# A change to a kernel

A Trainium2 kernel in raw Bass. Each change is traced through the code before it is run; then its result is given, and at the end why.

## The inputs

From the reference program:

~~~python
D_MODEL = 1024
BATCH = 1
SEQ = 128
DEPTH = 2
DEC_BATCH = 1
DEC_SEQ = 512
PAST_LEN = 128
GRID_W = 64
N_MIXERS = 2
N_ATTN_LAYERS = (DEPTH + 1) // 2
N_SSM_LAYERS = DEPTH // 2
N_HEADS = 16
N_KV_HEADS = 4
HEAD_DIM = 64
Q_WIDTH = N_HEADS * HEAD_DIM
KV_WIDTH = N_KV_HEADS * HEAD_DIM
WINDOW = 128
BLOCK = 128
ROPE_BASE = 10000.0
SSM_WIDTH = D_MODEL
SSM_GROUP = 16
N_GROUPS = SSM_WIDTH // SSM_GROUP
STATE = 64
SSM_CHUNK = 128
D_FF = -(-8 * D_MODEL // (3 * 256)) * 256
DN_ALPHA = (2 * DEPTH) ** 0.25
DN_BETA = (8 * DEPTH) ** -0.25
LN_EPS = 1e-5
NEG_INF = -1e30
kernel_name = "hybrid_swa_s5_diffusion_step"
~~~

The reference program's inputs, by name, type and shape:

~~~text
x_prompt: float32 [1, 128, 1024]
x_sample: float32 [1, 512, 1024]
cache_k: float32 [1, 1, 128, 4, 64]
cache_v: float32 [1, 1, 128, 4, 64]
state_ssm_re: float32 [1, 1, 2, 64, 64]
state_ssm_im: float32 [1, 1, 2, 64, 64]
c: float32 [1, 1024]
c_ctx: float32 [1024]
w_ada: float32 [2, 1024, 6144]
b_ada: float32 [2, 6144]
ln_g: float32 [2, 2, 1024]
ln_b: float32 [2, 2, 1024]
w_qkv: float32 [1, 1024, 1536]
w_o: float32 [1, 1024, 1024]
attn_sink: float32 [1, 16]
ssm_w_in: float32 [1, 1024, 1024]
ssm_lam_re: float32 [1, 2, 64, 64]
ssm_lam_im: float32 [1, 2, 64, 64]
ssm_log_dt: float32 [1, 2, 64]
ssm_b_re: float32 [1, 2, 64, 64, 16]
ssm_b_im: float32 [1, 2, 64, 64, 16]
ssm_c_re: float32 [1, 2, 64, 16, 64]
ssm_c_im: float32 [1, 2, 64, 16, 64]
ssm_d: float32 [1, 1024]
ssm_w_glu: float32 [1, 1024, 2048]
ssm_w_out: float32 [1, 1024, 1024]
ffn_w1: float32 [2, 1024, 2816]
ffn_w3: float32 [2, 1024, 2816]
ffn_w2: float32 [2, 2816, 1024]
~~~

## The kernel

This version passes the check below. Parts that the changes do not touch are left out, as marked.

~~~python
from contextlib import ExitStack, nullcontext
import numpy as np
import concourse.bass as bass
from concourse import mybir
ACT = mybir.ActivationFunctionType
ALU = mybir.AluOpType
F32 = mybir.dt.float32
F32R = mybir.dt.float32r
P = 128
D = 1024
KT = D // P
CTX = 128
LAT = 512
TOK = CTX + LAT
HALF = TOK // 2
# ... lines 16 to 18 left out
HD = 64
GROUPS = 64
GCH = 16
STATE = 64
CHUNK = 8
NCHUNK = TOK // CHUNK
CCH = CTX // CHUNK
LCH = LAT // CHUNK
# ... lines 27 to 30 left out
SLOTS = 4
MODQ = 6 * KT
QUAD = P // SLOTS
PHASES = [(0, 8), (8, 8), (16, 6)]
assert sum(_n for _, _n in PHASES) * P == FF
# ... lines 36 to 41 left out
BASE, COUNT = {}, {}
# ... lines 43 to 47 left out
ADA = 2 * MODQ
ADA_FIRST, ADA_SECOND = 2 * KT, MODQ + 2 * KT
ADA_SECOND_AT, ADA_THIRD_AT = BASE["wo"] + SLOTS, BASE["glu"] + SLOTS
# ... lines 51 to 69 left out
def host_constants():
# ... lines 71 to 82 left out
    for p in range(P):
        axis, half, f = (p % HD) // 32, (p % 32) // 16, p % 16
# ... lines 85 to 92 left out
    def link(self, ins):
        self.n += 1
        ins.then_inc(self.sem, 1)
        self.eng.wait_ge(self.sem, self.value())
# ... lines 97 to 101 left out
def hybrid_step(nc, I, O):
    ctx = ExitStack()
    with ctx:
# ... lines 105 to 109 left out
        def place(name, shape, dt=F32, at=None):
            size = int(np.prod(shape[1:])) * 4
            size = (size + 31) // 32 * 32
            where = top[0] if at is None else at
            t = nc.alloc_sbuf_tensor_at(name, shape, dt, offset=where)
            if at is None:
                top[0] += size
            return t, where + size
        def sb(name, shape, dt=F32):
            return place(name, shape, dt)[0]
        X = sb("X", [P, KT, TOK])
        RAW = sb("RAW", [P, SLOTS, KT, P])
        WH = sb("WH", [P, SLOTS, KT, P], F32R)
        WL = sb("WL", [P, SLOTS, KT, P], F32R)
        IDENT = sb("IDENT", [P, P])
        MEANW = sb("MEANW", [P, P])
        ONE = sb("ONE", [P, 2])
        PV1 = sb("PV1", [P, P])
        PV2 = sb("PV2", [P, 56])
        MODS = sb("MODS", [P, 2, MODQ, 2])
        SC = sb("SC", [P, KT, QUAD])
        SUMS = sb("SUMS", [P, GCH])
        FOLD = sb("FOLD", [P, KT, 2])
        NS = sb("NS", [P, 6, 5])
        rows_at = top[0]
        ROWS = sb("ROWS", [P, SLOTS * P])
        mt_at = top[0]
        MT = sb("MT", [P, 2, 2, P])
# ... lines 138 to 144 stand in the diff
        HL, e = place("HL", [P, KT, TOK], F32R, at=e)
        GT, e = place("GT", [P, 2, TOK], at=e)
        HT, ffn_end = place("HT", [P, 2, TOK], at=e)
        ACC, e = place("ACC", [P, TOK], at=ffn_end - 4 * 4 * TOK)
        PIVOT, e = place("PIVOT", [P, TOK], at=e)
        SQA, _e = place("SQA", [P, 3, TOK], at=common_end + 12 * 4 * TOK)
        SQB, _e = place("SQB", [P, 3, TOK], at=xl_at + 4 * 4 * TOK)
        YT, e = place("YT", [P, 2, TOK], at=common_end + 2 * 4 * TOK)
        XM, e = place("XM", [P, 2, TOK], at=e)
        RSTD, e = place("RSTD", [P, TOK], at=e)
        RT, e = place("RT", [P, TOK], at=e)
        STD, ln_end = place("STD", [P, TOK], at=e)
        XN, e = place("XN", [P, 5, D], at=ln_end)
        SV, e = place("SV", [P, 2, P], at=e)
        ADA1, ada_end = place("ADA1", [P, SLOTS, 2, 4 * P], at=common_end)
# ... lines 160 to 170 left out
        S, e = place("S", [P, 8, 4 * P], at=e)
        PT, e = place("PT", [P, 4, 4, P], at=e)
        KN, _e = place("KN", [P, 2 * P], at=e - 4 * 2 * P)
# ... lines 174 to 181 left out
        Q1, _e = place("Q1", [P, CHUNK, 4, GCH], at=rows_at)
# ... lines 183 to 193 left out
        POW, e = place("POW", [P, 2, 9, GROUPS], at=bp_at)
# ... lines 195 to 204 left out
        SINH, e = place("SINH", [GROUPS, P], at=e)
        T1, e = place("T1", [GROUPS, P], at=e)
        T2, e = place("T2", [GROUPS, P], at=e)
        T3, e = place("T3", [GROUPS, P], at=e)
        GM, e = place("GM", [GROUPS, 6, 2, STATE], at=e)
        LDT, e = place("LDT", [GROUPS, 2], at=e)
        assert e <= bp_at
        LAM_DMAS, SSM_DMAS = 6, 12
        ENT, e = place("ENT", [P, 4, 2, 8, NCHUNK], at=xh_at)
# ... lines 214 to 227 stand in the diff
        assert e <= nc.sbuf_usable_end, (e, nc.sbuf_usable_end)
        B_SCR = nc.dram_tensor("b_scratch", (ITEMS, P, 8 * P), F32, kind="Internal").ap()
        C_SCR = nc.dram_tensor("c_scratch", (ITEMS, P, 8 * P), F32, kind="Internal").ap()
        M_SCR = nc.dram_tensor("m_scratch", (2, 2, SLOTS, MODQ * P), F32, kind="Internal").ap()
        K_SCR = nc.dram_tensor("k_scratch", (GROUPS, 2 * GCH, 15 * GCH), F32, kind="Internal").ap()
        U_SCR = nc.dram_tensor("u_scratch", (D, TOK), F32, kind="Internal").ap()
        GAIN, e = place("GAIN", [P, D], at=ffn_end)
        OFFSET, e = place("OFFSET", [P, D], at=e)
        OUTN, e = place("OUTN", [P, 5, D], at=e)
        assert e <= nc.sbuf_usable_end, (e, nc.sbuf_usable_end)
        PS = psum("PS", [P, 8, 512])
        PSF = PS[:, :, :].rearrange("p b n -> p (b n)")
        def halves(bank):
            return PS[:, bank:bank + 2, 0:HALF]
        def by_half(ap):
            return ap.rearrange("p (h t) -> p h t", h=2)
        ada_in = [sem(f"ada_in{g}") for g in range(3)]
        raw_in = [sem(f"raw_in{u}") for u in range(SLOTS)]
        hi_ready = sem("hi_ready")
        lo_ready = sem("lo_ready")
        pe_done = sem("pe_done")
        psum_free = sem("psum_free")
# ... lines 250 to 265 left out
        rows_read = sem("rows_read")
        rows_out = sem("rows_out")
# ... lines 268 to 270 left out
        mods_read = sem("mods_read")
        ada_done = sem("ada_done")
# ... lines 273 to 289 left out
        (lam_in, ssm_in, ssm_a, ssm_v, ssm_t, bb_ready, g_ready, kern_ps, ks_copied, ks_ready, bp_ready, bt_ps, bt_ready,
         inc_ps, inc_a, inc_v, scan_t, scan_done, ent_a, ent_v, y_ps, y_ready, yt_ps, fin_ps,
         fin_ready, fin_out, gelu_done, gelu_hi, gelu_lo) = [sem("s5_" + x) for x in (
# ... lines 293 to 299 left out
        toep_in = [sem(f"s5_toep_in{u}") for u in range(2)]
        cp_in = [sem(f"s5_cp_in{u}") for u in range(2)]
        pchain = Chain(nc.gpsimd, pool_chain)
        def loop(eng, trips):
            return eng.Fori(0, trips) if trips > 1 else nullcontext(0)
        def panel_parts(name, i, u):
# ... lines 306 to 316 left out
            if name.startswith("up"):
                layer, ph = int(name[2]), int(name[3])
                w = I["ffn_w1" if u % 2 == 0 else "ffn_w3"][layer].rearrange("(k p) n -> p k n", p=P)
                return [(full, w[:, :, bass.ds(PHASES[ph][0] * P + 256 * i + P * (u // 2), P)])]
            if name.startswith("down"):
                layer, ph = int(name[4]), int(name[5])
# ... lines 323 to 331 left out
        def load_turn(sp, name, i, first=False, after_ada=0):
            for u in range(SLOTS):
                n = BASE[name] + SLOTS * i + u
                if after_ada:
                    sp.wait_ge(ada_done, after_ada - SLOTS + 1 + u)
                elif not first:
                    sp.wait_ge(hi_ready, n - SLOTS + 1)
                    sp.wait_ge(lo_ready, n - SLOTS + 1)
# ... lines 340 to 351 left out
        def load_ada(sp, first, count, dense=None):
            layer, col = divmod(first, MODQ)
            w = I["w_ada"][layer].rearrange("(u k p) n -> u p k n", p=P, u=SLOTS)
            def body(i, peeled=False):
                for u in range(SLOTS):
                    if not peeled:
                        sp.wait_ge(ada_done, first + SLOTS * i + u - SLOTS + 1)
                    elif dense:
                        sp.wait_ge(hi_ready, dense - SLOTS + 1 + u)
                        sp.wait_ge(lo_ready, dense - SLOTS + 1 + u)
                    src = w[u][:, :, bass.ds(SLOTS * P * i + P * col, SLOTS * P)]
                    sp.dma_start(RAW[:, u].rearrange("p k m -> p (k m)").rearrange("p (k n) -> p k n", k=2), src
                                 ).then_inc(raw_in[u], 64)
            if dense is None:
                with sp.Fori(0, count // SLOTS) as i:
                    body(i)
            else:
                body(0, peeled=True)
                with sp.Fori(1, count // SLOTS) as i:
                    body(i)
        def split_hi(n, u, ada, first=False):
# ... lines 373 to 376 left out
        def split_lo(n, u):
            nc.vector.wait_ge(hi_ready, n + 1)
            nc.vector.tensor_tensor(WL[:, u], RAW[:, u], WH[:, u].bitcast(F32), ALU.subtract).then_inc(lo_ready, 1)
        def stage_loop(eng, name, body):
            trips = COUNT[name] // SLOTS
# ... lines 382 to 393 left out
        def pe_stage(pe, name, moving_h, moving_l, kt=KT, ready=None, count=0, paced=False):
# ... lines 395 to 404 left out
            def split_panel(n):
# ... lines 406 to 412 left out
                pe.wait_ge(hi_ready, n + 1)
                pe.wait_ge(lo_ready, n + 1)
# ... lines 415 to 465 left out
        def pe_ada(pe, group, bank):
            a = SLOTS * group
            before = 0 if a < ADA_FIRST else ADA_SECOND_AT if a < ADA_SECOND else ADA_THIRD_AT
            if group:
                pe.wait_ge(rows_read, group)
            for k in range(2):
                for u in range(SLOTS):
                    if k == 0 and 0 < group < GROUPS_IN[0]:
                        pe.wait_ge(ada_in[group - 1], 64 * SLOTS)
                    elif k == 0:
                        pe.wait_ge(raw_in[u], 64 * (group + 1) + 16 * before - (16 * ADA_APART if group else 0))
                    ins = nc.tensor.matmul(PS[QUAD * u:QUAD * u + QUAD, bank, :], SC[:, 2 * u + k, :],
                                           ADA_BUF[group if group < GROUPS_IN[0] else 0][:, u, k],
                                           start=(k == 0), stop=(k == 1))
                    if k == 1:
                        ins.then_inc(ada_done, 1)
        ADA_PARTS = [(0, 0, 2, 3, 0), (0, 2, 6, 7, 0), (1, 0, 2, 7, P), (1, 2, 6, 7, 0)]
        GROUPS_IN = [4, 12, 16, 24]
        def act_rows(group, bank):
            a = nc.scalar
            a.wait_ge(ada_done, SLOTS * group + SLOTS)
            if group > GROUPS_IN[0]:
                a.wait_ge(rows_out, 32 * (group - GROUPS_IN[0]))
            elif group:
# ... lines 490 to 502 stand in the diff
            n = (end - first) * KT
            for s in range(2):
                for u in range(SLOTS):
                    row = (2 * u + s) * n
                    g.dma_start(MT[row % P:row % P + n, part % 2, row // P], M_SCR[layer, s, u].rearrange("(q p) -> q p", p=P)
                                [first * KT:end * KT, :]).then_inc(mt_in, 16)
        def pe_first_mods(pe):
            def columns(group):
                pe.wait_ge(rows_read, group + 1)
                for q in range(SLOTS):
                    c = 2 * (SLOTS * group + q)
                    ins = nc.tensor.matmul(PS[:, 2, c:c + 2], ROWS[:, P * q:P * q + P], SUMS[:, 0:2],
                                           start=True, stop=True)
                ins.then_inc(rows_t, 1)
            for group in range(GROUPS_IN[0]):
# ... lines 518 to 521 left out
        def pe_mods(pe, part):
            layer, first, end, bank, c0 = ADA_PARTS[part]
            n = 2 * (end - first) * KT
            pe.wait_ge(mt_in, 16 * 2 * SLOTS * part)
            pe.wait_ge(rows_read, GROUPS_IN[max(part, 2)])
            folds = [(half, c) for half in range(n // 32) for c in range(0, P, n)]
            for half, c in folds:
                ins = nc.tensor.matmul(PS[:, bank, c0:c0 + n], MT[:, part % 2, half, :], IDENT[:, c:c + n],
                                       start=((half, c) == folds[0]), stop=((half, c) == folds[-1]))
            ins.then_inc(mods_ps, 1)
# ... lines 532 to 542 left out
        def pe_norm(pe, q):
            if q == 0:
                pe.wait_ge(ssm_a, 7)
            bank = 0 if q < 3 else 6
# ... lines 547 to 566 left out
        v_link = vchain.link
        def act_gated(name, func):
            base = BASE[name]
            def body(i, last):
                for c in range(2):
                    n = base + SLOTS * i + 2 * c
                    nc.scalar.wait_ge(pe_done, n + 1)
                    nc.scalar.activation(by_half(GT[:, c, :]), halves(4 * c), func).then_inc(silu_done, 1)
# ... lines 575 to 583 left out
        def dve_gated(name, pairs_before):
            base = BASE[name]
            def body(i, last):
                for c in range(2):
# ... lines 588 to 599 left out
                    one = bass.ds(2 * i + c, 1)
# ... lines 601 to 656 left out
        def dve_residual(name, layer, gate):
            base = BASE[name]
            v = nc.vector
            def body(i, last):
                for u in range(SLOTS):
# ... lines 662 to 664 left out
                    col = MODS[:, layer, bass.ds(gate * KT + SLOTS * i + u, 1), :].rearrange("p a s -> p (a s)")
                    for s, b, cols, where in stream_parts(layer == 1):
                        if layer == 0:
                            src, dst = PS[:, 2 * u + b, cols], tile[:, where]
                        else:
                            src = PS[:, 2 * u + b, 0:HALF].rearrange("p (t c) -> p t c", c=NCHUNK)[:, :, cols]
                            dst = tile[:, HALF * b:HALF * b + HALF].rearrange("p (t c) -> p t c", c=NCHUNK)[:, :, cols]
# ... lines 672 to 680 left out
        def dve_residual_norm(name, layer, gate, q):
# ... lines 682 to 684 left out
            def residual(k):
                v.wait_ge(pe_done, base + k + 1)
                col = MODS[:, layer, gate * KT + k, :]
                for s, b, cols, where in stream_parts(layer == 1):
                    if layer == 0:
                        src, dst = PS[:, 2 * (k % SLOTS) + b, cols], X[:, k, where]
                    else:
                        src = PS[:, 2 * (k % SLOTS) + b, 0:HALF].rearrange("p (t c) -> p t c", c=NCHUNK)[:, :, cols]
                        dst = X[:, k, HALF * b:HALF * b + HALF].rearrange("p (t c) -> p t c", c=NCHUNK)[:, :, cols]
# ... lines 694 to 769 left out
        def dve_mods(part):
            v = nc.vector
            layer, first, end, bank, c0 = ADA_PARTS[part]
# ... lines 773 to 797 left out
        def dve_norm(q):
            v = nc.vector
            bank = 0 if q < 3 else 6
# ... lines 801 to 841 left out
        def act_norm_shift(q, k):
            a = nc.scalar
            a.wait_ge(ln_y, KT * q + k + 1)
            src, dst = YT[:, k % 2, :], X[:, k, :]
            if q == 1:
                src, dst = src.rearrange("p (c t) -> p t c", t=CHUNK), perm_view(dst)
# ... lines 848 to 903 left out
        def dve_modulate(r, layer, shift, before):
# ... lines 905 to 908 left out
            for k in range(KT):
# ... lines 910 to 914 left out
                for s in range(2):
                    cols = slice(0, CTX) if s == 0 else slice(CTX, TOK)
                    src, dst = X[:, k, cols], XM[:, k % 2, cols]
# ... lines 918 to 941 left out
        def pe_attention_start(pe):
# ... lines 943 to 945 left out
            for bank in range(2):
                for b in range(2):
                    for d in range(2):
                        c0 = CTX + P * (2 * bank + b)
# ... lines 950 to 984 left out
        def queries(block, B):
            first = 0 if block is None else block * P + CTX
            return QKVT[:, 4 * B:4 * B + 4, bass.ds(first, P)]
        def attended(T, block, B, pair):
            first = 0 if block is None else block * P + CTX
# ... lines 990 to 994 left out
        def mask(block):
            first = 4 * P if block == 0 else 0
# ... lines 997 to 1077 left out
        def pe_scores(pe, t):
# ... lines 1079 to 1082 left out
            for j in range(2):
                for h in range(2):
                    if t:
                        pe.wait_ge(att_max, 4 * (t - 1) + 2 * j + h + 1)
                    rows = slice(HD * h, HD * h + HD)
# ... lines 1088 to 1092 left out
                for h in range(2 if block is not None else 0):
                    rows = slice(HD * h, HD * h + HD)
                    first = P * first_key(block)
                    nc.tensor.matmul(PS[:, 2 * j + h, P:P * kt], QR[rows, (t // 2) % 2, 2 * pair + j, :],
                                     KR[rows, B, first:first + P * (kt - 1)], start=True, stop=True).then_inc(att_s, 1)
        def pe_attention(pe):
            pe.wait_ge(att_kv, 5)
            pe_scores(pe, 0)
            for t, (block, B, pair) in enumerate(STEPS):
# ... lines 1102 to 1117 left out
                for k in range(kt):
                    val = VN[:, 0, :] if block is None else CV[:, :] if k == 0 else VN[:, first_key(block) + k, :]
                    for h in range(2):
                        c0 = P * B + HD * h
# ... lines 1122 to 1125 left out
        NB = GROUPS // 8
        FWD, BWD = slice(0, STATE), slice(STATE, P)
        def complex_mult(eng, chn, out_re, out_im, ar, ai, br, bi, t1, t2, minus_bi=None):
# ... lines 1129 to 1134 left out
        def pool_ssm_start(g):
            g.wait_ge(att_ol, len(STEPS))
            by_group = lambda a: a.rearrange("d g p -> g d p")
            g.dma_start(LAM[:, 0], by_group(I["ssm_lam_re"][0])).then_inc(lam_in, 16)
            g.dma_start(LAM[:, 1], by_group(I["ssm_lam_im"][0])).then_inc(lam_in, 16)
            g.dma_start(GM[:, 4], by_group(I["state_ssm_re"][0, 0])).then_inc(lam_in, 16)
            g.dma_start(GM[:, 5], by_group(I["state_ssm_im"][0, 0])).then_inc(lam_in, 16)
            for d in range(2):
                g.dma_start(LDT[:, d:d + 1], I["ssm_log_dt"][0, d].rearrange("(g a) -> g a", a=1)).then_inc(lam_in, 16)
            for r, nm in enumerate(("re", "im")):
                for d in range(2):
                    rows = slice(STATE * d, STATE * d + STATE)
                    g.dma_start(BB[rows, r], I["ssm_b_" + nm][0, d].rearrange("g p m -> p g m")).then_inc(ssm_in, 16)
# ... lines 1148 to 1152 left out
            for s in range(4):
                src = I["ssm_d"][0:1, :].rearrange("a (b g n) -> a b g n", g=4, n=GCH)[:, :, s, :]
                g.dma_start(DB[32 * s:32 * s + GCH], src.to_broadcast([GCH, ITEMS, GCH])).then_inc(ssm_in, 16)
# ... lines 1156 to 1176 left out
        def act_powers():
            a = nc.scalar
            a.wait_ge(ssm_v, 4)
            a.activation(POWX[0:64, :, 1:10, :], POW[0:64], ACT.Copy).then_inc(ssm_a, 1)
            a.activation(POWX[0:64, :, 0, :], POW[0:64, :, 0, :], ACT.Copy).then_inc(ssm_a, 1)
            a.activation(POWX[64:P, :, 0:9, :], POW[64:P][:, :, ::-1, :], ACT.Copy).then_inc(ssm_a, 1)
            a.activation(POWX[64:P, :, 9, :], POW[64:P, :, 0, :], ACT.Copy).then_inc(ssm_a, 1)
        def dve_discretise():
            v = nc.vector
            chn = vchain
            tt, ts = v.tensor_tensor, v.tensor_scalar
# ... lines 1188 to 1198 left out
            ts(ZI[:, :], ZI[:, :], 3.1415925, -3.1415925, ALU.min, ALU.max).then_inc(ssm_v, 1)
# ... lines 1200 to 1219 left out
        def dve_powers():
            v = nc.vector
            chn, ts = vchain, nc.vector.tensor_scalar
            v.wait_ge(ssm_a, 5)
            chn.link(v.memset(POW[:, 0, 0, :], 1.0))
            chn.link(v.memset(POW[:, 1, 0, :], 0.0))
            chn.link(v.tensor_copy(POW[:, :, 1, :], AC[:, 0:2, :]))
            for have in (1, 2, 4):
                pw = lambda r: POW[:, r, 1:have + 1, :]
                by = lambda r: POW[:, r, have:have + 1, :].to_broadcast([P, have, GROUPS])
                tmp = [PW1[:, 0:have * GROUPS].rearrange("p (k g) -> p k g", g=GROUPS),
                       PW2[:, 0:have * GROUPS].rearrange("p (k g) -> p k g", g=GROUPS)]
                out = lambda r: POW[:, r, have + 1:2 * have + 1, :]
                ins = complex_mult(v, chn, out(0), out(1), pw(0), pw(1), by(0), by(1), *tmp)
                if have < 4:
                    chn.link(ins)
                else:
# ... lines 1237 to 1245 stand in the diff
            chn.link(v.tensor_tensor(DB[:, :, :], DB[:, :, :], SUMS[:, :].unsqueeze(1).to_broadcast([P, ITEMS, GCH]), ALU.mult))
        def pool_inputs(g):
            g.wait_ge(ssm_in, 16 * SSM_DMAS)
            g.wait_ge(ssm_a, 5)
            coef = [AC[:, 2 + r, :].unsqueeze(2).to_broadcast([P, GROUPS, GCH]) for r in range(2)]
            pchain.link(g.tensor_tensor(BW1[:, :, :], BB[:, 0], coef[1], ALU.mult))
            pchain.link(g.tensor_tensor(BW2[:, :, :], BB[:, 1], coef[1], ALU.mult))
            pchain.link(g.tensor_tensor(BB[:, 0], BB[:, 0], coef[0], ALU.mult))
            pchain.link(g.tensor_tensor(BB[:, 0], BB[:, 0], BW2[:, :, :], ALU.subtract))
            pchain.link(g.tensor_tensor(BB[:, 1], BB[:, 1], coef[0], ALU.mult))
            g.tensor_tensor(BB[:, 1], BB[:, 1], BW1[:, :, :], ALU.add).then_inc(bb_ready, 1)
# ... lines 1257 to 1259 left out
        def pe_ssm_start(pe, u):
# ... lines 1261 to 1267 left out
            if u >= 2:
                pe.wait_ge(psum_free, BASE["wo"] + (8 if u == 3 else 4 + u))
                first = 6 if u == 3 else 2
# ... lines 1271 to 1275 left out
        def dve_kernels(b):
            v = nc.vector
            T, slot, half = b // 2, b % 2, slice(64 * (b % 2), 64 * (b % 2) + 64)
# ... lines 1279 to 1281 left out
            part = W1[:, :, :, :].rearrange("p g k n -> p k g n")
# ... lines 1283 to 1296 left out
        def dve_sums(b):
# ... lines 1298 to 1301 left out
            v.tensor_tensor(mid, mid, DB[:, b, :], ALU.add).then_inc(ks_ready, 1)
# ... lines 1303 to 1309 left out
        def pool_powers(g, b):
# ... lines 1311 to 1320 left out
            g.tensor_tensor(out[1], out[1], Q1[:, :, :, :], ALU.add).then_inc(bp_ready, 1)
# ... lines 1322 to 1338 left out
        def act_item(b, bank):
# ... lines 1340 to 1348 left out
            a.activation(KS[:, 0:7 * GCH], PS[:, bank, 0:7 * GCH], ACT.Copy).then_inc(ks_copied, 1)
            a.activation(KM[:, :], PS[:, bank, 7 * GCH:P], ACT.Copy).then_inc(ks_copied, 1)
            a.activation(KS[:, 7 * GCH:15 * GCH], PS[:, bank + 1, 0:P], ACT.Copy).then_inc(ks_copied, 1)
# ... lines 1352 to 1370 left out
        def scan_views():
            return [(FWD, slice(0, CCH), slice(1, 1 + CCH)), (FWD, slice(CCH, NCHUNK), slice(CCH + 2, CCH + 2 + LCH)),
                    (BWD, slice(0, CCH), slice(CCH, 0, -1)), (BWD, slice(CCH, NCHUNK), slice(CCH + 1 + LCH, CCH + 1, -1))]
        def entering_views():
            return [(FWD, slice(0, CCH), slice(0, CCH)), (FWD, slice(CCH, NCHUNK), slice(CCH + 1, CCH + 1 + LCH)),
                    (BWD, slice(0, CCH), slice(CCH - 1, None, -1)), (BWD, slice(CCH, NCHUNK), slice(CCH + LCH, CCH, -1))]
        def load_u8(eng, quarter):
            eng.wait_ge(u_out[quarter], 16 * 2)
            gs = slice(16 * quarter, 16 * quarter + 16)
            for t in range(CHUNK):
                eng.dma_start(U8[GCH * t:GCH * t + GCH, gs, :], U_SCR.rearrange("(g c) n -> c g n", c=GCH)
                              [:, gs, NCHUNK * t:NCHUNK * t + NCHUNK]).then_inc(u_in[quarter], 16)
        def load_bt(eng, T):
            eng.dma_start(BT_BUF[T % 5].rearrange("p (b g) r n -> p b (g r n)", b=2),
                          B_SCR[2 * T:2 * T + 2].rearrange("b p n -> p b n")).then_inc(bt_in[T], 16)
        def pool_ssm(g):
            g.wait_ge(xl_ready, 3 * KT)
            for T in range(2):
                load_bt(g, T)
            for m in range(KT):
                g.wait_ge(psum_free, BASE["win"] + m + 1)
# ... lines 1392 to 1404 stand in the diff
            if T >= 2:
                eng.wait_ge(y_ps, T - 1)
# ... lines 1407 to 1467 stand in the diff
            ins.then_inc(fin_ps, 1)
        def scan_inputs(engine, T, parts, done):
# ... lines 1470 to 1476 stand in the diff
                    ins = engine.tensor_copy(dst, src)
                ins.then_inc(done, 1)
        def entering(engine, T, parts, done):
# ... lines 1480 to 1561 stand in the diff
                v.wait_ge(gelu_hi, m + 1)
                v.tensor_tensor(XL[:, m, :], YIN[:, m, :], XH[:, m, :].bitcast(F32), ALU.subtract).then_inc(gelu_lo, 1)
        def XBANK(k):
            return 4 + 2 * (k % 2)
        def dve_out(v):
            v.wait_ge(ln_rs, 4)
            v.wait_ge(gains_in, 32)
            v_link(v.tensor_scalar(NS[:, 3, :], NS[:, 3, :], -0.5, None, ALU.mult))
            for b in range(5):
                v.wait_ge(out_t, b + 1)
                at = 1024 * (b % 4)
                v.scalar_tensor_tensor(out=OUTN[:, b, :], in0=PSF[:, at:at + D], scalar=NS[:, 0, b:b + 1], in1=GAIN[:, :],
                                       op0=ALU.subtract, op1=ALU.mult).then_inc(out_a, 1)
                v.wait_ge(out_a, b + 1)
                v.scalar_tensor_tensor(out=OUTN[:, b, :], in0=OUTN[:, b, :], scalar=NS[:, 3, b:b + 1], in1=OFFSET[:, :],
                                       op0=ALU.mult, op1=ALU.add).then_inc(out_v, 1)
        def out_pieces(b):
            pieces, i = [], P * b
            while i < P * b + P:
                t, c = divmod(i, NCHUNK)
                stop = min(P * b + P, i - c + (CCH if c < CCH else NCHUNK))
                dst, c0 = (O["y_prompt"], c) if c < CCH else (O["y_sample"], c - CCH)
# ... lines 1584 to 1587 left out
        def store_tokens(eng, half):
            for b in range(5):
                eng.wait_ge(out_v, b + 1)
                for rows, dst in out_pieces(b)[half::2]:
                    eng.dma_start(dst, OUTN[rows, b, :]).then_inc(out_dma, 16)
# ... lines 1593 to 1615 left out
        def _(sp):
            rows = [(0, 0, I["b_ada"].rearrange("l (q p) -> (l q) p", p=P)),
                    (0, 96, I["ln_g"].rearrange("l i (k p) -> (l i k) p", p=P)),
                    (1, 0, I["ln_b"].rearrange("l i (k p) -> (l i k) p", p=P)),
                    (1, 32, I["c_ctx"].rearrange("(k p) -> k p", p=P)),
                    (1, 40, I["c"].rearrange("b (k p) -> (b k) p", p=P)),
                    (1, 48, I["ssm_d"].rearrange("b (k p) -> (b k) p", p=P))]
            for t, r, src in rows:
                sp.dma_start(SV[r:r + src.shape[0], t, :], src).then_inc(small_in, 16)
            sp.dma_start(IDENT[:, :], I["k_ident"]).then_inc(const_in, 16)
            load_first_ada(sp)
            load_turn(sp, "qkv", 0, after_ada=SLOTS)
            load_turn(sp, "qkv", 1)
            load_turn(sp, "qkv", 2)
            load_turn(sp, "wo", 0)
            load_ada(sp, ADA_FIRST, MODQ - ADA_FIRST, dense=ADA_SECOND_AT)
            load_ada(sp, MODQ, ADA_SECOND - MODQ)
            load_turn(sp, "wo", 1, after_ada=ADA_SECOND)
# ... lines 1634 to 1641 stand in the diff
                    load_stage(sp, name)
            store_tokens(sp, 0)
            sp.wait_ge(out_dma, 16 * sum(len(out_pieces(b)) for b in range(5)))
            sp.wait_ge(kv_out, 32)
        @block.scalar
        def _(a):
            for b in range(5):
                src = I["x_prompt"][0] if b == 0 else I["x_sample"][0][P * (b - 1):P * b, :]
                a.dma_start(XN[:, b, :], src).then_inc(x_in, 16)
# ... lines 1651 to 1656 left out
            for k in range(KT):
                a.wait_ge(x_t, k + 1)
                a.activation(X[:, k, :], PSF[:, XBANK(k) * 512:XBANK(k) * 512 + TOK], ACT.Copy).then_inc(x_ready, 1)
# ... lines 1660 to 1665 left out
            a.dma_start(MASK[:, :], I["k_masks"]).then_inc(attn_in, 16)
            a.dma_start(ROPE[:, 0, :], I["k_rope"][0]).then_inc(attn_in, 16)
            a.dma_start(ROPE[:, 1, :], I["k_rope"][1]).then_inc(attn_in, 16)
            a.dma_start(CK[:, :], I["cache_k"][0, 0].rearrange("s h d -> s (h d)")).then_inc(attn_in, 16)
            a.dma_start(CV[:, :], I["cache_v"][0, 0].rearrange("s h d -> s (h d)")).then_inc(attn_in, 16)
            a.dma_start(SINK[:, :], I["attn_sink"][0:1, :].to_broadcast([P, HEADS])).then_inc(sink_in, 16)
# ... lines 1672 to 1694 left out
            last = 3
# ... lines 1696 to 1698 left out
        def _(v):
# ... lines 1700 to 1703 left out
            v.tensor_reduce(SUMS[:, :], IDENT[:, :].rearrange("p (u s) -> p s u", u=SLOTS)[:, 0:GCH, :],
                            mybir.AxisListType.X, ALU.add).then_inc(sums_ready, 1)
# ... lines 1706 to 1742 left out
            last = 3
# ... lines 1744 to 1813 left out
~~~

## The check

Each version is built for the chip and then run in the instruction-level simulator with its race detector on. The run must end, and the outputs must be finite and agree with the reference within bounds. A version can fail by a data race, a semaphore race, a deadlock, NaN or inf, wrong values, a read of memory that it has not written, or a refusal by the build. The simulator fills memory that was never written with NaN and refuses most reads of bytes that still belong to an earlier tile.

## Change 1, to the kernel above

~~~diff
--- before.py
+++ after.py
@@ -138,7 +138,8 @@
         XH = sb("XH", [P, KT, TOK], F32R)
         xl_at = top[0]
         XL = sb("XL", [P, KT, TOK], F32R)
-        AR, AI = sb("AR", [P, 2, GROUPS]), sb("AI", [P, 2, GROUPS])
+        HG = GROUPS // 2
+        ARI = sb("ARI", [P, 2, 2, 2, HG])
         H0, FINS = sb("H0", [P, 2, GROUPS]), sb("FINS", [P, 2, GROUPS])
         common_end = top[0]
         HH, e = place("HH", [P, KT, TOK], F32R, at=common_end)
@@ -214,14 +215,13 @@
         YIN, e = place("YIN", [P, KT, TOK], at=xl_at)
         BTX, _e = place("BTX", [P, 3, 8, 2, P], at=xh_at)
         U8, e = place("U8", [P, GROUPS, NCHUNK], at=common_end)
-        ST, st_end = place("ST", [P, TOK // CHUNK + 2, 2, GROUPS], at=common_end + 4 * KT * TOK)
+        ST, st_end = place("ST", [P, TOK // CHUNK + 2, 2, 2, HG], at=common_end + 4 * KT * TOK)
         BT, e = place("BT", [P, 2, 8, 2, P], at=st_end)
         UT, _e = place("UT", [P, SLOTS, TOK], at=e)
         CPL, e = place("CPL", [P, 2, 2, 2, 4, P], at=st_end)
         TOEP, e = place("TOEP", [P, 2, 8, P], at=e)
         YC, _e = place("YC", [NCHUNK, CHUNK, P], at=e)
-        SC1, e = place("SC1", [P, 2, 2, GROUPS], at=e)
-        SC2, e = place("SC2", [P, 2, 2, GROUPS], at=e)
+        SC1, e = place("SC1", [P, 2, 2, 2 * HG], at=e)
         BT_BUF = [BT[:, 0], BT[:, 1], BTX[:, 0], BTX[:, 1], BTX[:, 2]]
         assert xh_at + 4 * KT * TOK == xl_at
         FIN, e = place("FIN", [GROUPS, 2, P], at=e)
@@ -490,13 +490,19 @@
                 a.wait_ge(rows_t, group)
             a.activation(ROWS[:, :], PS[:, bank, :], ACT.Copy).then_inc(rows_read, 1)
         def pool_ada(part):
+            for group in range(GROUPS_IN[part - 1], GROUPS_IN[part]):
+                pool_rows(part, group)
+            pool_columns(part)
+        def pool_rows(part, group):
             g = nc.gpsimd
             layer, first, end, bank, c0 = ADA_PARTS[part]
-            for group in range(GROUPS_IN[part - 1], GROUPS_IN[part]):
-                g.wait_ge(rows_read, group + 1)
-                at = SLOTS * P * group - MODQ * P * layer
-                for s in range(2):
-                    g.dma_start(M_SCR[layer, s][:, at:at + SLOTS * P], ROWS[s:P:QUAD, :]).then_inc(rows_out, 16)
+            g.wait_ge(rows_read, group + 1)
+            at = SLOTS * P * group - MODQ * P * layer
+            for s in range(2):
+                g.dma_start(M_SCR[layer, s][:, at:at + SLOTS * P], ROWS[s:P:QUAD, :]).then_inc(rows_out, 16)
+        def pool_columns(part):
+            g = nc.gpsimd
+            layer, first, end, bank, c0 = ADA_PARTS[part]
             g.wait_ge(rows_out, 32 * (GROUPS_IN[part] - GROUPS_IN[0]))
             if part == 3:
                 g.wait_ge(mods_ps, 2)
@@ -1237,9 +1243,9 @@
                     ins.then_inc(ssm_v, 1)
             v.wait_ge(ssm_v, 4)
             for r in range(2):
-                chn.link(v.tensor_copy(AR[:, r, :], POW[:, 0, 8, :]))
-            chn.link(v.tensor_copy(AI[:, 0, :], POW[:, 1, 8, :]))
-            chn.link(ts(AI[:, 1, :], POW[:, 1, 8, :], -1.0, None, ALU.mult))
+                chn.link(v.tensor_copy(ARI[:, :, 0, r, :], POW[:, 0, 8, :].rearrange("p (h g) -> p h g", h=2)))
+            chn.link(v.tensor_copy(ARI[:, :, 1, 0, :], POW[:, 1, 8, :].rearrange("p (h g) -> p h g", h=2)))
+            chn.link(ts(ARI[:, :, 1, 1, :], POW[:, 1, 8, :].rearrange("p (h g) -> p h g", h=2), -1.0, None, ALU.mult))
             v.tensor_copy(H0[:, :, :], AC[:, 4:6, :]).then_inc(ssm_v, 1)
             v.wait_ge(ssm_v, 5)
             v.wait_ge(ssm_in, 16 * SSM_DMAS)
@@ -1392,13 +1398,19 @@
                 g.dma_start(U_SCR[P * m:P * m + P, :], UT[:, m % SLOTS, :]).then_inc(u_out[m // 2], 16)
                 if m % 2:
                     load_u8(g, m // 2)
-            pool_ada(3)
-            for T in range(POOL_TOEP, NB):
+            for kind, n in OUTPUT_ORDER:
+                if kind == "ada":
+                    pool_rows(3, GROUPS_IN[2] + n)
+                elif n + 2 < 6:
+                    load_toep(g, n + 2, range(4, CHUNK), toep_in[n % 2])
+                if (kind, n) == ("ada", 7):
+                    pool_columns(3)
+            for T in (6, 7):
                 load_toep(g, T, range(4, CHUNK), toep_in[T % 2])
             g.wait_ge(fin_ready, 1)
             for r, nm in enumerate(("new_re", "new_im")):
                 g.dma_start(O[nm][0, 0].rearrange("d g p -> g d p"), FIN[:, r, :].rearrange("g (d p) -> g d p", d=2)).then_inc(fin_out, 16)
-        POOL_TOEP = 3
+        POOL_TOEP = 2
         def sp_loads(T):
             return sum(9 if t < POOL_TOEP else 5 for t in range(T % 2, T + 1, 2))
         def load_toep(eng, T, shifts, loaded):
@@ -1407,61 +1419,93 @@
             for t in shifts:
                 src = K_SCR[8 * T:8 * T + 8, 0:GCH].rearrange("g m n -> m g n")[:, :, GCH * (7 - t):GCH * (7 - t) + P]
                 eng.dma_start(TOEP[GCH * t:GCH * t + GCH, T % 2, :, :], src).then_inc(loaded, 16)
-        def load_outputs_matrices(sp):
-            sp.wait_ge(inc_ps, NB)
-            for T in range(NB):
-                if T >= 2:
-                    sp.wait_ge(y_ps, T - 1)
-                sp.dma_start(CPL[:, T % 2].rearrange("p b r g n -> p b (r g n)"),
-                             C_SCR[2 * T:2 * T + 2].rearrange("b p n -> p b n")).then_inc(cp_in[T % 2], 16)
-                load_toep(sp, T, range(CHUNK if T < POOL_TOEP else 4), cp_in[T % 2])
+        def load_third(sp, n):
+            layer, col = divmod(ADA_SECOND + SLOTS * n, MODQ)
+            w = I["w_ada"][layer].rearrange("(u k p) n -> u p k n", p=P, u=SLOTS)
+            for u in range(SLOTS):
+                if n:
+                    sp.wait_ge(ada_done, ADA_SECOND + SLOTS * (n - 1) + u + 1)
+                else:
+                    sp.wait_ge(hi_ready, ADA_THIRD_AT - SLOTS + 1 + u)
+                    sp.wait_ge(lo_ready, ADA_THIRD_AT - SLOTS + 1 + u)
+                sp.dma_start(RAW[:, u].rearrange("p k m -> p (k m)").rearrange("p (k n) -> p k n", k=2),
+                             w[u][:, :, P * col:P * col + SLOTS * P]).then_inc(raw_in[u], 64)
+        def load_output_matrices(sp, T):
+            if T >= 2:
+                sp.wait_ge(y_ps, T - 1)
+            else:
+                sp.wait_ge(inc_ps, NB)
+            sp.dma_start(CPL[:, T % 2].rearrange("p b r g n -> p b (r g n)"),
+                         C_SCR[2 * T:2 * T + 2].rearrange("b p n -> p b n")).then_inc(cp_in[T % 2], 16)
+            load_toep(sp, T, range(CHUNK if T < POOL_TOEP else 4), cp_in[T % 2])
+        def sp_ssm(sp):
+            load_third(sp, 0)
+            load_output_matrices(sp, 0)
+            load_third(sp, 1)
+            load_output_matrices(sp, 1)
+            load_third(sp, 2)
+            load_third(sp, 3)
+            for T in range(2, 6):
+                load_output_matrices(sp, T)
+                if T + 2 < 8:
+                    load_third(sp, T + 2)
+            for T in range(6, NB):
+                load_output_matrices(sp, T)
+        OUTPUT_ORDER = [("ada", 0), ("ada", 1), ("ada", 2), ("y", 0), ("ada", 3), ("y", 1), ("ada", 4), ("y", 2), ("ada", 5),
+                        ("y", 3), ("ada", 6), ("ada", 7)] + [("y", T) for T in range(4, 8)]
+        def inputs_by(T):
+            return 2 * (T + 1) + 2 * max(T - 3, 0), 2 * min(T + 1, 4)
+        def pe_outputs(pe, T):
+            pe.wait_ge(cp_in[T % 2], 16 * sp_loads(T))
+            if T >= POOL_TOEP:
+                pe.wait_ge(toep_in[T % 2], 16 * 4 * sum(t >= POOL_TOEP for t in range(T % 2, T + 1, 2)))
+            pe.wait_ge(ent_a, entered_by(T)[0])
+            if T >= 4:
+                pe.wait_ge(ent_v, entered_by(T)[1])
+            if T >= 2:
+                pe.wait_ge(y_ready, T - 1)
+            for g in range(8):
+                out = PS[0:NCHUNK, 2 * (T % 2) + g // 4, P * (g % 4):P * (g % 4) + P]
+                nc.tensor.matmul(out, U8[:, 8 * T + g, :], TOEP[:, T % 2, g, :], start=True, stop=False)
+                for r in range(2):
+                    ins = nc.tensor.matmul(out, ENT[:, T % 4, r, g, :], CPL[:, T % 2, g // 4, r, g % 4, :], start=False, stop=(r == 1))
+            ins.then_inc(y_ps, 1)
+        def pe_output_transposes(pe, b):
+            pe.wait_ge(y_ready, b + 1)
+            if b:
+                pe.wait_ge(gelu_done, b)
+            for t in range(CHUNK):
+                ins = nc.tensor.transpose(PS[:, 4 + t // 4, NCHUNK * (t % 4):NCHUNK * (t % 4) + NCHUNK],
+                                          YC[:, t, :], IDENT[0:NCHUNK, 0:NCHUNK])
+            ins.then_inc(yt_ps, 1)
+        def entered_by(T):
+            return 4 * min(T + 1, 4) + 2 * max(T - 3, 0), 2 * max(T - 3, 0)
         def pe_ssm(pe):
             pe.wait_ge(psum_free, BASE["win"] + KT)
             for T in range(NB):
                 pe.wait_ge(u_in[T // 2], 16 * CHUNK)
                 pe.wait_ge(bt_in[T], 16)
                 if T >= 2:
-                    pe.wait_ge(inc_a, 2 * T - 2)
-                    pe.wait_ge(inc_v, 2 * T - 2)
+                    pe.wait_ge(inc_a, inputs_by(T - 2)[0])
+                    pe.wait_ge(inc_v, inputs_by(T - 2)[1])
                 for g in range(8):
                     for r in range(2):
                         c0 = 256 * (g % 2) + P * r
                         ins = nc.tensor.matmul(PS[:, 4 * (T % 2) + g // 2, c0:c0 + NCHUNK], BT_BUF[T % 5][:, g, r, :],
                                                U8[:, 8 * T + g, :], start=True, stop=True)
                 ins.then_inc(inc_ps, 1)
-            pe.wait_ge(inc_a, 2 * NB)
-            pe.wait_ge(inc_v, 2 * NB)
-            for group in range(GROUPS_IN[2], GROUPS_IN[3]):
-                pe_ada(pe, group, 7)
-            for T in range(NB + 1):
-                if T < NB:
-                    pe.wait_ge(cp_in[T % 2], 16 * sp_loads(T))
-                    if T >= POOL_TOEP:
-                        pe.wait_ge(toep_in[T % 2], 16 * 4 * sum(t >= POOL_TOEP for t in range(T % 2, T + 1, 2)))
-                    pe.wait_ge(ent_a, 2 * T + 2)
-                    pe.wait_ge(ent_v, 2 * T + 2)
-                    if T >= 2:
-                        pe.wait_ge(y_ready, T - 1)
-                    for g in range(8):
-                        out = PS[0:NCHUNK, 2 * (T % 2) + g // 4, P * (g % 4):P * (g % 4) + P]
-                        nc.tensor.matmul(out, U8[:, 8 * T + g, :], TOEP[:, T % 2, g, :], start=True, stop=False)
-                        for r in range(2):
-                            ins = nc.tensor.matmul(out, ENT[:, T % 4, r, g, :], CPL[:, T % 2, g // 4, r, g % 4, :], start=False, stop=(r == 1))
-                    ins.then_inc(y_ps, 1)
-                if T:
-                    b = T - 1
-                    if T == NB:
-                        pe.wait_ge(gelu_done, NB - 2)
-                        pe_mods(pe, 3)
-                        pe.wait_ge(mods_read, 4)
-                    pe.wait_ge(y_ready, b + 1)
-                    pe.wait_ge(rows_read, GROUPS_IN[3])
-                    if b >= 2:
-                        pe.wait_ge(gelu_done, b - 1)
-                    for t in range(CHUNK):
-                        ins = nc.tensor.transpose(PS[:, 4 + 2 * (b % 2) + t // 4, NCHUNK * (t % 4):NCHUNK * (t % 4) + NCHUNK],
-                                                  YC[:, t, :], IDENT[0:NCHUNK, 0:NCHUNK])
-                    ins.then_inc(yt_ps, 1)
+            pe.wait_ge(inc_a, inputs_by(NB - 1)[0])
+            pe.wait_ge(inc_v, inputs_by(NB - 1)[1])
+            for kind, n in OUTPUT_ORDER:
+                if kind == "ada":
+                    pe_ada(pe, GROUPS_IN[2] + n, 7)
+                else:
+                    pe_outputs(pe, n)
+                    if n:
+                        pe_output_transposes(pe, n - 1)
+            pe_mods(pe, 3)
+            pe_output_transposes(pe, NB - 1)
+            pe.wait_ge(mods_read, 4)
             pe.wait_ge(y_ready, NB)
             for r in range(2):
                 ins = nc.tensor.transpose(PS[0:GROUPS, 0, P * r:P * r + P], FINS[:, r, :], IDENT[:, :])
@@ -1470,7 +1514,7 @@
             engine.wait_ge(inc_ps, T + 1)
             for rows, chunks, slots in parts:
                 src = PS[rows, 4 * (T % 2):4 * (T % 2) + 4, :].rearrange("p b (g r c) -> p (b g) r c", g=2, r=2)[:, :, :, chunks]
-                dst = ST[rows, slots, :, 8 * T:8 * T + 8].rearrange("p c r g -> p g r c")
+                dst = ST[rows, slots, T // 4, :, 8 * (T % 4):8 * (T % 4) + 8].rearrange("p c r g -> p g r c")
                 if engine is nc.scalar:
                     ins = engine.activation(dst, src, ACT.Copy)
                 else:
@@ -1480,82 +1524,94 @@
             if T >= 4:
                 engine.wait_ge(y_ps, T - 3)
             for rows, chunks, slots in parts:
-                src = ST[rows, slots, :, 8 * T:8 * T + 8].rearrange("p c r g -> p r g c")
+                src = ST[rows, slots, T // 4, :, 8 * (T % 4):8 * (T % 4) + 8].rearrange("p c r g -> p r g c")
                 dst = ENT[rows, T % 4, :, :, chunks]
                 if engine is nc.scalar:
                     ins = engine.activation(dst, src, ACT.Copy)
                 else:
                     ins = engine.tensor_copy(dst, src)
                 ins.then_inc(done, 1)
+        ACT_ORDER = [("rows", 0), ("rows", 1), ("ent", 0), ("rows", 2), ("ent", 1), ("yc", 0), ("rows", 3), ("ent", 2), ("yc", 1),
+                     ("gelu", 0), ("rows", 4), ("ent", 3), ("yc", 2), ("gelu", 1), ("rows", 5), ("yc", 3), ("gelu", 2), ("rows", 6),
+                     ("rows", 7)] + [(kind, T + d) for T in range(4, NB) for kind, d in (("ent", 0), ("yc", 0), ("gelu", -1))] + [
+                     ("gelu", NB - 1)]
         def act_ssm():
             a = nc.scalar
             a.wait_ge(pe_done, BASE["win"] + KT)
             for T in range(2, 5):
                 load_bt(a, T)
             for T in range(NB):
-                scan_inputs(a, T, scan_views()[0:2], inc_a)
+                scan_inputs(a, T, scan_views()[0:2 if T < 4 else 4], inc_a)
                 if T < 3:
                     load_bt(a, T + 5)
             for group in range(GROUPS_IN[2], GROUPS_IN[3]):
                 act_rows(group, 7)
             a.wait_ge(scan_done, 1)
-            for T in range(4):
-                entering(a, T, entering_views()[0::2], ent_a)
-            for T in range(NB + 1):
-                if T < NB:
-                    a.wait_ge(y_ps, T + 1)
-                    if T:
-                        a.wait_ge(yt_ps, T)
+            for kind, n in ACT_ORDER:
+                if kind == "rows":
+                    act_rows(GROUPS_IN[2] + n, 7)
+                elif kind == "ent":
+                    if n in (0, 4):
+                        a.wait_ge(scan_done, 1 + n // 4)
+                    entering(a, n, entering_views() if n < 4 else entering_views()[0::2], ent_a)
+                elif kind == "yc":
+                    a.wait_ge(y_ps, n + 1)
+                    if n:
+                        a.wait_ge(yt_ps, n)
                     a.activation(YC[:, :].rearrange("c t (g n) -> c g t n", n=GCH),
-                                 PSF[0:NCHUNK, 1024 * (T % 2):1024 * (T % 2) + 1024].rearrange("c (g t n) -> c g t n", g=8, n=GCH),
+                                 PSF[0:NCHUNK, 1024 * (n % 2):1024 * (n % 2) + 1024].rearrange("c (g t n) -> c g t n", g=8, n=GCH),
                                  ACT.Copy).then_inc(y_ready, 1)
-                    if T + 4 < NB:
-                        entering(a, T + 4, entering_views()[0::2], ent_a)
-                if T:
-                    a.wait_ge(yt_ps, T)
-                    a.activation(by_half(YIN[:, T - 1, :]), halves(4 + 2 * ((T - 1) % 2)), ACT.Gelu_apprx_tanh).then_inc(gelu_done, 1)
+                else:
+                    a.wait_ge(yt_ps, n + 1)
+                    a.activation(by_half(YIN[:, n, :]), halves(4), ACT.Gelu_apprx_tanh).then_inc(gelu_done, 1)
             a.wait_ge(fin_ps, 1)
             a.activation(FIN[:, :, :].rearrange("g r n -> g (r n)"), PS[0:GROUPS, 0, 0:2 * P], ACT.Copy).then_inc(fin_ready, 1)
             a.wait_ge(y_ps, NB)
             for m in range(KT):
                 a.wait_ge(gelu_done, m + 1)
                 a.activation(XH[:, m, :], YIN[:, m, :], ACT.Copy).then_inc(gelu_hi, 1)
+        def scan_views_of(half):
+            both = ST[:, 0:2 * (CCH + 1), half].rearrange("p (a s) r g -> p a s (r g)", s=CCH + 1)
+            one = ST[:, :, half].rearrange("p s r g -> p s (r g)")
+            return both, one
+        def run(half, trips, first, n, count0):
+            v = nc.vector
+            both, one = scan_views_of(half)
+            with loop(v, trips) as i:
+                for u in range(16):
+                    c = count0 + 3 * 16 * i + 3 * u
+                    s = first + 16 * i + u
+                    if n == 2:
+                        last = both[:, :, bass.ds(s - 1, 1), :].rearrange("p a s n -> p (a s) n")
+                        now = both[:, :, bass.ds(s, 1), :].rearrange("p a s n -> p (a s) n")
+                    else:
+                        last, now = one[:, bass.ds(s - 1, 1)], one[:, bass.ds(s, 1)]
+                    t = SC1[:, 0:n]
+                    v.tensor_tensor(t, last.unsqueeze(2).to_broadcast([P, n, 2, 2 * HG]),
+                                    ARI[:, half].rearrange("p t r g -> p t (r g)").unsqueeze(1).to_broadcast([P, n, 2, 2 * HG]),
+                                    ALU.mult).then_inc(scan_t, 1)
+                    v.wait_ge(scan_t, c + 1)
+                    v.tensor_tensor(now, now, t[:, :, 0], ALU.add).then_inc(scan_t, 1)
+                    t = t.rearrange("p n t (r g) -> p n t r g", r=2)
+                    now = now.rearrange("p n (r g) -> p n r g", r=2)
+                    v.wait_ge(scan_t, c + 2)
+                    v.tensor_tensor(now, now, t[:, :, 1, ::-1, :], ALU.add).then_inc(scan_t, 1)
+                    v.wait_ge(scan_t, c + 3)
         def dve_ssm():
             v = nc.vector
-            v_link(v.memset(ST[:, 0, :, :], 0.0))
-            v_link(v.tensor_copy(ST[:, CCH + 1, :, :], H0[:, :, :]))
-            for T in range(NB):
+            v_link(v.memset(ST[:, 0], 0.0))
+            v_link(v.tensor_copy(ST[:, CCH + 1], H0[:, :, :].rearrange("p r (h g) -> p h r g", h=2)))
+            for T in range(4):
                 scan_inputs(v, T, scan_views()[2:4], inc_v)
-            v.wait_ge(inc_a, 2 * NB)
-            v.wait_ge(inc_v, 2 * NB)
-            both = ST[:, 0:2 * (CCH + 1)].rearrange("p (a s) r g -> p a s (r g)", s=CCH + 1)
-            def run(trips, first, n, count0):
-                with loop(v, trips) as i:
-                    for u in range(UN):
-                        c = count0 + 4 * UN * i + 4 * u
-                        s = first + UN * i + u
-                        if n == 2:
-                            last = both[:, :, bass.ds(s - 1, 1), :].rearrange("p a s (r g) -> p (a s) r g", r=2)
-                            now = both[:, :, bass.ds(s, 1), :].rearrange("p a s (r g) -> p (a s) r g", r=2)
-                        else:
-                            last, now = ST[:, bass.ds(s - 1, 1)], ST[:, bass.ds(s, 1)]
-                        shape = [P, n, 2, GROUPS]
-                        ar = AR[:, :, :].unsqueeze(1).to_broadcast(shape)
-                        ai = AI[:, :, :].unsqueeze(1).to_broadcast(shape)
-                        t1, t2 = SC1[:, 0:n], SC2[:, 0:n]
-                        v.tensor_tensor(t1, last, ar, ALU.mult).then_inc(scan_t, 1)
-                        v.tensor_tensor(t2[:, :, ::-1, :], last, ai, ALU.mult).then_inc(scan_t, 1)
-                        v.wait_ge(scan_t, c + 1)
-                        v.tensor_tensor(now, now, t1, ALU.add).then_inc(scan_t, 1)
-                        v.wait_ge(scan_t, c + 3)
-                        v.tensor_tensor(now, now, t2, ALU.add).then_inc(scan_t, 1)
-                        v.wait_ge(scan_t, c + 4)
-                return count0 + 4 * UN * trips
             UN = 16
-            c = run(CCH // UN, 1, 2, 0)
-            run((LCH - CCH) // UN, 2 * CCH + 2, 1, c)
-            v.tensor_copy(FINS[:, :, :], ST[:, CCH, :, :]).then_inc(scan_done, 1)
-            for T in range(NB):
+            for half in range(2):
+                v.wait_ge(inc_a, inputs_by(4 * half + 3)[0])
+                v.wait_ge(inc_v, inputs_by(4 * half + 3)[1])
+                c = 3 * LCH * half
+                run(half, CCH // UN, 1, 2, c)
+                run(half, (LCH - CCH) // UN, 2 * CCH + 2, 1, c + 3 * CCH)
+                v.tensor_copy(FINS[:, :, HG * half:HG * half + HG], ST[:, CCH, half]).then_inc(scan_done, 1)
+            for T in range(4, NB):
                 entering(v, T, entering_views()[1::2], ent_v)
             dve_mods(3)
             for m in range(KT):
@@ -1634,8 +1690,7 @@
             for name, _n in STAGES[2:]:
                 if name == "glu":
                     load_turn(sp, name, 0)
-                    load_ada(sp, ADA_SECOND, ADA - ADA_SECOND, dense=ADA_THIRD_AT)
-                    load_outputs_matrices(sp)
+                    sp_ssm(sp)
                     for i in range(1, COUNT[name] // SLOTS):
                         load_turn(sp, name, i, after_ada=ADA if i == 1 else 0)
                 else:
~~~

### Trace

1. Hunks in order.
 - AR and AI give way to `ARI [P,2,2,2,HG]`, HG = 32.
 - ST becomes `[P,82,2,2,HG]`, SC1 becomes `[P,2,2,64]`, SC2 goes, and FIN follows SC1.
 - `pool_ada` splits into `pool_rows` and `pool_columns` (rows_read, rows_out, M_SCR).
 - `dve_powers` fills ARI.
 - The Pool tail walks `OUTPUT_ORDER`, and POOL_TOEP goes 3 to 2 (toep_in).
 - SP gets `load_third`, `load_output_matrices` and `sp_ssm` (raw_in, cp_in).
 - PE gets `pe_outputs`, `pe_output_transposes` and an interleaved order (banks 0-3, 4-5, 7).
 - `scan_inputs` and `entering` index ST by half.
 - ACT gets `ACT_ORDER`.
 - DVE scans two halves with three ops a step (scan_t, scan_done).
 - The SP glu stage calls `sp_ssm`.

2. Space. AR plus AI was 2·2·64·4 = 1024 bytes, and ARI is 2·2·2·32·4 = 1024. ST keeps 82·128·4 bytes. SC1 keeps 1024 bytes and SC2's 1024 are freed. Nothing grows.
 Does SC1 fall on BT or UT while they are live? CPL is 16384 bytes, TOEP 8192 and YC 4096, so SC1 starts at st_end + 28672. BT is 16384 bytes and UT follows it with 4·640·4 = 10240, ending at st_end + 26624. There is no overlap.

3. Coefficients. Is every ARI element written before the scan? `ARI[:, :, 0, r, :]` for r = 0, 1 receives the real part, `ARI[:, :, 1, 0, :]` the imaginary part and `ARI[:, :, 1, 1, :]` its negation. All four (t, r) pairs in both halves are written, each through `chn.link`, on the engine that reads them later.
 The product with `last` gives t[0] = re·last, and t[1] = (im·last_re, −im·last_im). Adding `t[:, :, 1, ::-1, :]` puts −im·last_im in the real part and im·last_re in the imaginary part, which is a complex multiply.

4. Scan counts. `run(half, 1, 1, 2, c)` does 16 steps of 3 increments, 48 = 3·CCH. The next `run` has (64−16)/16 = 3 trips, 48 steps, 144 increments. A half totals 192 = 3·LCH, so half 1 starts at 192. The first step waits 1, 2, 3; the last of half 0 waits 190, 191, 192. The waits match.
 Slots: the joint run covers slots 1..16 and 18..33, and the single run covers 34..81. ST has 82. Operands have at most three free dims, such as [n,2,64] and [n,2,32].

5. Scan inputs. `scan_views()[0:2 if T < 4 else 4]` makes ACT increment inc_a by 2 for T = 0..3 and by 4 for T = 4..7. DVE increments inc_v by 2 for T = 0..3. `inputs_by(3)` is (8, 8) and `inputs_by(7)` is (16 + 8, 8) = (24, 8), which equal the totals 24 and 8.
 Does DVE's half-0 scan touch what ACT still writes? ACT then writes `T // 4 == 1`, and the scan takes index half = 0. The bytes differ. PE's bank reuse at T = 2 waits (2, 2), at T = 7 `inputs_by(5)` = (16, 8), each reached only when the earlier group has been read.

6. SP order. `load_third(sp, 0)` waits on the glu turn 0 splits, then `load_output_matrices(sp, 0)` waits `inc_ps, NB`. `load_third` 1 to 3 need ada_done up to ADA_SECOND + 4·3 = 76, that is groups 16, 17 and 18. PE issues those three before its first output, so the RAW loads through third 3 can go out. cp_in[0] gets 1 + 8 = 9 increments of 16, and `sp_loads(0)` = 9.

7. PE order. After the input waits, `OUTPUT_ORDER` begins ada 0, ada 1, ada 2, y 0, ada 3. Groups 16, 17 and 18 each end at ada_done 68, 72 and 76, using bank 7, with `pe.wait_ge(rows_read, group)` before each. Then `pe_outputs(pe, 0)` waits cp_in, then `pe.wait_ge(ent_a, entered_by(0)[0])`, where `entered_by(0)` = (4·1 + 0, 0), so ent_a must be 4. Ada 3 (group 19) stands after that wait in PE's program.

8. Who raises ent_a? Only `entering(a, n, ..., ent_a)` in ACT's walk of `ACT_ORDER`; DVE's calls use ent_v. The question is what ACT does before that walk. Two unmarked lines remain in `act_ssm`, between the scan inputs and the walk:
 `for group in range(GROUPS_IN[2], GROUPS_IN[3]):`
 `act_rows(group, 7)`
 followed by the kept `a.wait_ge(scan_done, 1)`. GROUPS_IN[2..3] is 16..24, so ACT still runs all eight groups first, and `ACT_ORDER` then asks for ("rows", 0..7) again.

9. Trace of that loop. `act_rows(16)` waits `ada_done >= 4·16 + 4 = 68`, and `rows_out >= 32·12 = 384`. PE's group 16 gives 68 and ACT copies. Group 17 waits 72 and rows_out 416; Pool's `pool_rows(3, 16)` supplies that. Group 18 waits 76 and 448. Group 19 waits ada_done ≥ 80.
 The increments to 80 come from `pe_ada(pe, 19, 7)`, which PE issues only after `pe_outputs(pe, 0)`. That waits for ent_a ≥ 4, which ACT raises only after the loop has finished. The cycle is ACT(group 19) on PE(ada 3), PE(y 0) on ACT(ent 0).

10. Could another source break the cycle? ada_done is incremented only in `pe_ada` among the printed lines, and PE executes its own stream in program order. Pool stops at ("y", 0): `load_toep(g, 2, ...)` carries `eng.wait_ge(y_ps, T - 1)` with y_ps ≥ 1, and y_ps comes from the same blocked `pe_outputs`. SP stops at T = 2 on y_ps ≥ 1 as well. DVE finishes both halves and stops at `entering(v, 4, ...)` on `y_ps, T - 3` = 1. All five streams wait.

11. Does some fault come earlier? ENT lies at xh_at, over BTX. Its first write would be ACT's ent 0, never reached here. CPL covers BT only after `inc_ps, NB`. ROWS copies for groups 16 to 18 wait on rows_out for the previous stores. Bank 7 is written by group 16 after `inc_a` 24 and `inc_v` 8, so all scan-input reads are over; groups 17 and 18 wait on rows_read. No race shows in that stretch.
 The duplicated rows would also break the counts later, since rows_read would be raised twice for each group, but execution does not get there.

12. Weighing. The retained row loop makes the wait cycle on every schedule, because both waits are in fixed program order and neither has another source. The remaining new accesses before that point close. The forecast is a hang: ACT waiting for ada_done 80 and PE waiting for ent_a 4.

Verdict before the run: it deadlocks (chance of passing: 2 in 100).

### Result

The version failed with a data race.

~~~text
RaceCondition: Single-core race (core 0)
WRITE(SC1_140) without proper synchronization with prior op READ(UT_136) that updates s5_u_out3 to 32, but this WRITE only waited on s5_u_out3 >= 0. The prior op is SDMA packets on SWDGE queue 0 (qPoolDynamic) engines 0,1,2,3,4,5,6,7,8,9,10,11,12,13,14,15 (#93 on engine 0).
Prior Instruction I-7395 :  PL DMACopy wait:S[psum_free]>=96 out=[dt.float32@u_scratch_set+573440:[[640, 128], [1, 640]]] in=[dt.float32@UT_136_set+1920:[[2560, 128], [1, 640]]] queue=qPoolDynamic mode=Copy oob_is_err=True cce_op=AluOpType.bypass single_packet=False ant_dge_precooked=False  update:S[s5_u_out3]+=16
Current Instruction I-4983 : DVE TensorTensor wait:S[s5_inc_v]>=8 out=[dt.float32@SC1_140_set:[[256, 128], [1, 256]]] in=[dt.float32@ST_134_set:[[10496, 128], [2176, 2], [0, 2], [1, 64]], dt.float32@ARI_67_set:[[256, 128], [0, 2], [1, 128]]] op=AluOpType.mult  update:S[s5_scan_t]++1
~~~

## Trying a fix

Step 2 misses that `YC, _e = place(...)` leaves `e` at TOEP's end, st_end + 24576. SC1 starts there, inside UT's slot 3 (24064 to 26624), which Pool's store of m = 7 reads. Its completion is `s5_u_out3` 32. The half-0 scan now waits only for T = 0 to 3, hence `u_in[0]` and `u_in[1]`; the old scan waited for all eight. SC1 also lies on YC, which ACT now fills while half 1 scans. SC1 therefore needs bytes free throughout both halves. Placing it and FIN after YC risks the space limit. Row 7 of XL is read in `win` before any `inc_ps`, lies past BTX's spill, and becomes YIN row 7 only after `scan_done` 2. The retained `act_rows` loop must go too: steps 8 and 9 describe its deadlock.

~~~diff
--- before.py
+++ after.py
@@ -222,5 +222,5 @@
         TOEP, e = place("TOEP", [P, 2, 8, P], at=e)
         YC, _e = place("YC", [NCHUNK, CHUNK, P], at=e)
-        SC1, e = place("SC1", [P, 2, 2, 2 * HG], at=e)
+        SC1, _e = place("SC1", [P, 2, 2, 2 * HG], at=xl_at + 7 * 4 * TOK)
         BT_BUF = [BT[:, 0], BT[:, 1], BTX[:, 0], BTX[:, 1], BTX[:, 2]]
         assert xh_at + 4 * KT * TOK == xl_at
@@ -1545,7 +1545,4 @@
                 if T < 3:
                     load_bt(a, T + 5)
-            for group in range(GROUPS_IN[2], GROUPS_IN[3]):
-                act_rows(group, 7)
-            a.wait_ge(scan_done, 1)
             for kind, n in ACT_ORDER:
                 if kind == "rows":
~~~

SC1 now takes 1024 of the 2560 bytes of row 7, clear of UT, YC and BTX. DVE's wait on `inc_ps` orders it after PE's XL reads, and ACT's wait for `scan_done` 2 precedes the row's gelu. FIN moves down to TOEP's end and is written only after the last YC transpose. With the loop gone, each row group is copied once, and the five printed orders run through. The remaining risk is a left-out line or another close wait in the interleaving. Chance of passing: 77 in 100.

The patched version passed the check.

The run confirms that the patched version passes; it was not run on a chip. The move of SC1 cures the race and keeps the early half-0 scan; it adds no wait. Deleting the row loop removes a deadlock that no run showed, and no run tested either hunk alone. That `win` reads row 7 of XL, and that FIN placed after YC risks the limit, rest partly on left-out lines.

## Why change 1 failed

The rule comes from the message: a write must be ordered after an earlier read of the same bytes. Before the change, product 7 protected these bytes: PE issued it only after `u_in[3]`, whose loads follow the full count of `u_out[3]`, and the scan waited for all its copies.

Results on a chip could be wrong: the Trainium skill's DMA page gives the completion semaphore as the available ordering, so the store may pick up scan products.

The trace in hindsight. Step 2 went wrong with "SC1 starts at st_end + 28672" and "There is no overlap." It added YC's 4096 bytes without checking which variable receives the end.

Step 5 then asked whether the earlier scan touches bytes ACT still writes, but looked only at ST. Asking which semaphores (8, 8) implies, against the dropped wait for all of `2 * NB`, would have shown `u_out[3]` missing. Step 11's "No race shows in that stretch" is false for the same reason, and so is step 12's "The remaining new accesses before that point close."

The cycle of steps 8 to 10 holds on the printed code, but the race stopped the run first, so no run showed it. The patched version lacks it, because its second hunk deletes that loop. The forecast of a hang failed because the race, which comes first, was never seen.

To carry over. When a change starts a phase earlier by weakening its wait, recompute the address of each scratch buffer it writes, noting which variable takes each `place` result. Then check that the weaker wait still covers the last read and write of every buffer overlaid there, and that whatever next writes those bytes is ordered after the phase.
